# A change to a kernel

A Trainium2 kernel in Tile for eight cores. Each change is traced through the code before it is run; then its result is given, and at the end why.

## The inputs

From the reference program:

~~~python
D_MODEL = 2048
BATCH = 1
SEQ = 256
DEPTH = 2
CHUNK = 64
A_HEADS = 8
A_HEAD_DIM = 128
IDX_HEADS = 16
IDX_DIM = 64
TOPK_MAX = 256
Q_BLOCK = 128
B_HEADS = 16
B_KV_HEADS = 2
B_HEAD_DIM = 64
WINDOW = 128
WIN_CHUNKS = WINDOW // CHUNK
D_FF = 4 * D_MODEL
N_BUCKETS = 32
MAX_DISTANCE = 128
EPS = 1e-6
A_WIDTH = A_HEADS * A_HEAD_DIM
B_WIDTH = B_HEADS * B_HEAD_DIM
B_KV_WIDTH = B_KV_HEADS * B_HEAD_DIM
IN_SPLITS = (A_WIDTH, A_WIDTH, A_WIDTH, IDX_HEADS * IDX_DIM, IDX_DIM, IDX_HEADS, B_WIDTH, B_KV_WIDTH, B_KV_WIDTH)
IN_WIDTH = sum(IN_SPLITS)
kernel_name = "hybrid_dsa_swa_gated_trunk"
_drawn_inputs = setup_float32
def setup_float32(seed: int = 0) -> dict:
    key = jax.random.key(0)
    ks = jax.random.split(key, 13)
    f32 = jnp.float32
    def w(k, shape, fan_in):
        return jax.random.normal(k, shape, f32) * (fan_in ** -0.5)
    return {
        "x": jax.random.normal(ks[0], (BATCH, SEQ, D_MODEL), f32),
        "w_in": w(ks[1], (DEPTH, D_MODEL, IN_WIDTH), D_MODEL),
        "w_gate": w(ks[2], (DEPTH, D_MODEL, 2 * D_MODEL), D_MODEL),
        "w_branch_a": w(ks[3], (DEPTH, A_WIDTH, D_MODEL), A_WIDTH),
        "w_branch_b": w(ks[4], (DEPTH, B_WIDTH, D_MODEL), B_WIDTH),
        "w_out": w(ks[5], (DEPTH, D_MODEL, D_MODEL), D_MODEL),
        "w_up": w(ks[6], (DEPTH, D_MODEL, D_FF), D_MODEL),
        "w_down": w(ks[7], (DEPTH, D_FF, D_MODEL), D_FF),
        "norm_mix": 1.0 + 0.02 * jax.random.normal(ks[8], (DEPTH, D_MODEL), f32),
        "norm_mlp": 1.0 + 0.02 * jax.random.normal(ks[9], (DEPTH, D_MODEL), f32),
        "sinks": 0.5 * jax.random.normal(ks[10], (DEPTH, B_HEADS), f32),
        "rel_bias": 0.1 * jax.random.normal(ks[11], (N_BUCKETS, A_HEADS + B_HEADS), f32),
        "final_norm": 1.0 + 0.02 * jax.random.normal(ks[12], (D_MODEL,), f32),
    }
def setup_float32(seed=0):
    import zlib
    import numpy as np
    out = dict(_drawn_inputs(seed))
    spreads = {}
    factors = {'sinks': 8.0, 'rel_bias': 3.303, 'final_norm': 2.921}
    for name, (base, spread) in spreads.items():
        noise = np.random.default_rng([zlib.crc32(name.encode()), seed]).standard_normal(out[name].shape)
        drawn = base * np.exp(spread * noise) if base else spread * noise
        out[name] = __import__('jax').numpy.asarray(drawn.astype(out[name].dtype))
    for name, factor in factors.items():
        out[name] = (out[name] * factor).astype(out[name].dtype)
    return out
def setup_inputs():
    return {k: jnp.asarray(v).astype(jnp.bfloat16) for k, v in setup_float32(0).items()}
~~~

## The kernel

This version passes the check below.

~~~python
import numpy as np
import concourse.bass as bass
import ml_dtypes
from concourse import mybir
BF = mybir.dt.bfloat16
F32 = mybir.dt.float32
ALU = mybir.AluOpType
ACT = mybir.ActivationFunctionType
AX = mybir.AxisListType
RG = [list(range(8))]
CORES = ("core_a", "core_b", "hbm")
NEG = -1.0e30
TAKEN = -3.0e38
EPS = 1e-6
DEPTH = 2
D = 2048
def input_shard_spec():
    return {
        "w_branch_a": (None, None, CORES),
        "w_branch_b": (None, None, CORES),
        "w_out": (None, None, CORES),
        "w_up": (None, None, CORES),
        "w_down": (None, CORES, None),
        "norm_mlp": (None, CORES),
        "sinks": (None, CORES),
        "final_norm": (CORES,),
    }
def _bucket_onehot():
    rel = np.arange(127, -256, -1)
    n = np.abs(rel)
    large = np.full_like(n, 8)
    for t in (12, 16, 23, 32, 46, 64, 91):
        large += n >= t
    bucket = np.where(n < 8, n, large) + np.where(rel > 0, 16, 0)
    return (bucket[None, :] == np.arange(32)[:, None]).astype(np.float32)
def _admissible():
    c = np.arange(256) // 64
    return np.where(c[None, :] <= c[:, None], 0.0, NEG).astype(np.float32)
STARTUP = (
    "aP1 bP1 aSC bSC aP2a BT aTA aH*6 bP2a aKB bTA xH*6 aP2b xH*2 aS1 xH*2 bP2b aTE aV bV aS1x aS2 bH*2 aS3 bH*2 aG0 bH*2 aE0 "
    "bTE aD1 bG0 aD1x aD2 aD3 bE0 bS1 aG1 bS1x bS2 aE1 bS3 bD1 bG1 bD1x bE1 bD2 bD3 aBR aBX bBR bBX aO1 aO2 bO1 bO2 "
    "aU0 aU1 aU2 aU3 bU0 bU1 bU2 bU3"
)
SECOND = (
    "aN0 aN1 aN2 aN3 bN0 bN1 aM1 bN2 aM2 bN3 aP1 aSC aKB aP2a bM1 aTA aH*4 aP2b bM2 aH*4 aS1 aV aH*4 aS1x aS2 aS3 aG0 aE0 aH*4 "
    "aTE bP1 bSC bP2a aD1 aG1 aD1x aE1 aD2 aD3 bTA bH*2 bP2b bH*4 bS1 bV bH*2 bS1x bH*2 bS2 bS3 bH*2 aBR bH*4 bTE aBX "
    "bG0 bE0 aO1 bD1 bG1 aO2 bD1x bE1 bD2 bD3 aU0 bBR bBX aU1 aU2 bO1 aU3 bO2 aN0 aN1 bU0 aN2 bU1 aN3 bU2 aM1 bU3 aM2 bN0 aM3 "
    "bN1 bN2 bN3 bM1 bM2 bM3"
)
def _tokens(text):
    for t in text.split():
        name, _, n = t.partition("*")
        for _ in range(int(n or 1)):
            if name[0] == "x":
                yield "a" + name[1:]
                yield "b" + name[1:]
            else:
                yield name
def kernel(tc, ins, outs):
    nc = tc.nc
    out = outs[0]
    pid = nc.partition_id()
    bf = ml_dtypes.bfloat16
    def coll(outs, stream):
        outs = outs if isinstance(outs, list) else [outs]
        return tc.collective(replica_groups=RG, shared_outs=outs, sems=len(outs), stream=stream)
    def send(cc, out_ap, in_ap, slot=0, **pattern):
        recv = cc.sems[slot]
        inc = cc.remote_dma_broadcast_einops(out_ap, in_ap, remote_sem=recv, **pattern)
        cc.wait_inc(recv, inc, acquire=[out_ap])
    onehot_d = nc.inline_tensor(_bucket_onehot().astype(bf), name="onehot")
    adm_d = nc.inline_tensor(_admissible(), name="adm")
    ident_d = nc.inline_tensor(np.eye(128, dtype=np.float32), name="identity")
    sel_d = nc.inline_tensor(np.tile(np.eye(16, dtype=np.float32), (8, 8)), name="selsum")
    with (
        tc.sbuf_pool(name="cst", bufs=1) as cst,
        tc.sbuf_pool(name="wts", bufs=1) as wts,
        tc.sbuf_pool(name="wk", bufs=1) as wk,
        tc.psum_pool(name="ps", bufs=1) as ps,
        tc.tile_pool(name="dr", bufs=1, space=bass.MemoryType.DRAM) as dr,
    ):
        wdmas = []
        def wload(out_ap, in_ap):
            inst = nc.sync.dma_start(out=out_ap, in_=in_ap)
            depth = 4 if len(wdmas) < 26 else 3
            if len(wdmas) >= depth:
                tc.add_manual_dep(
                    inst.ins,
                    wdmas[-depth].ins.name,
                    mybir.DependencyInfo(mybir.DependencyClass.Sync, mybir.DependencyReason.DATA),
                    reason="pace weights",
                )
            wdmas.append(inst)
        def mmtile(name):
            return ps.tile([128, 512], F32, tag="mm", bufs=4, name=name)
        def attile(name):
            return ps.tile([128, 512], F32, tag="at", bufs=2, name=name)
        def tptile(name, dt=F32):
            return ps.tile([128, 512 if dt == F32 else 1024], dt, tag="tp", bufs=2, name=name)
        xo = []
        for b in range(2):
            t = wk.tile([128, 256], BF, tag=f"xo{b}", bufs=1, name=f"xo{b}")
            nc.sync.dma_start(out=t[:], in_=ins["x"][0, 128 * b : 128 * b + 128, bass.ds(pid * 256, 256)])
            xo.append(t)
        identf = cst.tile([128, 128], F32, name="identf")
        nc.scalar.dma_start(out=identf[:], in_=ident_d[:, :])
        gsb = cst.tile([128, 8], BF, name="gsb")
        def load_gain_mix(l):
            with nc.allow_non_contiguous_dma("small gains"):
                nc.scalar.dma_start(
                    out=gsb[:, 4 * l : 4 * l + 2], in_=ins["norm_mix"][l, bass.ds(pid * 256, 256)].rearrange("(k p) -> p k", p=128)
                )
        load_gain_mix(0)
        identb = cst.tile([128, 128], BF, name="identb")
        nc.vector.tensor_copy(identb[:], identf[:])
        gs = cst.tile([128, 8], F32, name="gs")
        onesf = cst.tile([128, 128], F32, name="onesf")
        nc.vector.memset(onesf[:], 1.0)
        onesb = cst.tile([128, 128], BF, name="onesb")
        nc.vector.memset(onesb[:], 1.0)
        nhalf = cst.tile([128, 1], F32, name="nhalf")
        nc.vector.memset(nhalf[:], -0.5)
        W = [dict() for _ in range(DEPTH)]
        def krows(ap):
            return ap.rearrange("(k p) c -> p k c", p=128)
        def kload(t, src, pieces):
            n = t.shape[1] // pieces
            for i in range(pieces):
                wload(t[:, n * i : n * i + n, :], krows(src(128 * n * i, 128 * n * i + 128 * n)))
        def load_idx(l):
            w_in = ins["w_in"]
            w = W[l]
            w["ki"] = wts.tile([128, 16, 144], BF, name="wki")
            kload(w["ki"][:, :, 64:144], lambda r0, r1: w_in[l, r0:r1, 4096:4176], 2)
            w["qi"] = wts.tile([128, 16, 128], BF, name="wqi")
            kload(w["qi"], lambda r0, r1: w_in[l, r0:r1, bass.ds(pid * 128 + 3072, 128)], 4)
        def load_att(l):
            w_in = ins["w_in"]
            w = W[l]
            w["tm"] = wts.tile([128, 16, 192], BF, name="wtm")
            for nm, off in (("qa", 0), ("ka", 1024), ("qb", 4176), ("kb", 5200), ("va", 2048)):
                if nm == "kb":
                    w["kb"] = wts.tile([128, 16, 128], BF, name="wkb")
                    kload(w["kb"][:, :, 0:64], lambda r0, r1: w_in[l, r0:r1, bass.ds((pid // 4) * 64 + off, 64)], 2)
                    continue
                if nm == "va":
                    t = w["tm"][:, :, 0:128]
                else:
                    t = w[nm] = wts.tile([128, 16, 128], BF, name="w" + nm)
                kload(t, lambda r0, r1: w_in[l, r0:r1, bass.ds(pid * 128 + off, 128)], 4)
                if l == 0 and nm == "ka":
                    bias_read()
            kload(w["tm"][:, :, 128:192], lambda r0, r1: w_in[l, r0:r1, bass.ds((pid // 4) * 64 + 5328, 64)], 2)
        def load_gate(l):
            w = W[l]
            for nm, off in (("ga", 0), ("gb", 2048)):
                w[nm] = wts.tile([128, 16, 256], BF, name="w" + nm)
                kload(w[nm], lambda r0, r1: ins["w_gate"][l, r0:r1, bass.ds(pid * 256 + off, 256)], 4)
        def load_branch(l):
            w = W[l]
            for nm, key in (("a", "w_branch_a"), ("b", "w_branch_b")):
                w[nm] = wts.tile([128, 8, 256], BF, name="wbr" + nm)
                kload(w[nm], lambda r0, r1: ins[key][l, r0:r1, :], 2)
        def load_out(l):
            w = W[l]
            w["o"] = wts.tile([128, 16, 256], BF, name="wout")
            kload(w["o"], lambda r0, r1: ins["w_out"][l, r0:r1, :], 4)
        def load_up(l):
            W[l]["up"] = []
            for i in range(4):
                t = wts.tile([128, 16, 256], BF, tag="mlp", bufs=8, name=f"wup{i}")
                kload(t, lambda r0, r1: ins["w_up"][l, r0:r1, 256 * i : 256 * i + 256], 4)
                W[l]["up"].append(t)
        def load_dn(l):
            W[l]["dn"] = []
            for i in range(4):
                t = wts.tile([128, 8, 512], BF, tag="mlp", bufs=8, name=f"wdn{i}")
                kload(t, lambda r0, r1: ins["w_down"][l, r0:r1, 512 * i : 512 * i + 512], 4)
                W[l]["dn"].append(t)
        KV = []
        kv = dict(
            kiz=cst.tile([128, 2, 256], BF, name="kiz"),
            kbz=cst.tile([128, 2, 256], BF, name="kbz"),
            ka=cst.tile([128, 256], BF, name="ka"),
            va=[cst.tile([128, 128], BF, name=f"va{b}") for b in range(2)],
            vb=[cst.tile([128, 2, 64], BF, name=f"vb{b}") for b in range(2)],
            vmix=cst.tile([128, 2, 64], BF, name="vmix"),
        )
        KV = [kv, kv]
        def zero_kv(l):
            for nm in ("kiz", "kbz"):
                nc.vector.memset(KV[l][nm][64:128, 0, :], 0.0)
                nc.vector.memset(KV[l][nm][0:64, 1, :], 0.0)
        C = {}
        def consts():
            ohb = wk.tile([32, 383], BF, tag="ohb", bufs=1, name="ohb")
            nc.scalar.dma_start(out=ohb[:], in_=onehot_d[:, :])
            tab = cst.tile([32, 24], BF, name="tab")
            nc.scalar.dma_start(out=tab[:], in_=ins["rel_bias"][:, :])
            C["raw"] = (ohb, tab)
        def consts_late():
            with nc.allow_non_contiguous_dma("small gains"):
                for l in range(2):
                    if l > 0:
                        load_gain_mix(l)
                    nc.scalar.dma_start(
                        out=gsb[:, 4 * l + 2 : 4 * l + 4], in_=ins["norm_mlp"][l, :].rearrange("(k p) -> p k", p=128)
                    )
            small = wk.tile([1, 512], BF, tag="small", bufs=1, name="small")
            nc.scalar.dma_start(out=small[0:1, 0:4], in_=ins["sinks"][:, :].rearrange("(o l) h -> o (l h)", o=1))
            nc.scalar.dma_start(out=small[0:1, 256:512], in_=ins["final_norm"][:].rearrange("(o c) -> o c", o=1))
            C["selsum"] = selsum = cst.tile([128, 128], F32, name="selsum")
            nc.scalar.dma_start(out=selsum[:], in_=sel_d[:, :])
            C["adm"] = []
            for b in range(2):
                t = cst.tile([16, 256], F32, name=f"adm{b}")
                nc.scalar.dma_start(out=t[:], in_=adm_d[bass.ds(pid * 16 + 128 * b, 16), :])
                C["adm"].append(t)
            C["small"] = small
        def consts2():
            ohb, tab = C["raw"]
            tab3 = cst.tile([32, 3], BF, name="tab3")
            nc.vector.tensor_copy(tab3[:, 0:1], tab[:, bass.ds(pid, 1)])
            nc.vector.tensor_copy(tab3[:, 1:3], tab[:, bass.ds(pid * 2 + 8, 2)])
            vps = tptile("vps")
            nc.tensor.matmul(vps[0:3, 0:383], tab3[:], ohb[:], start=True, stop=True)
            vrow = wk.tile([3, 384], BF, tag="vrow", bufs=1, name="vrow")
            nc.vector.tensor_copy(vrow[:, 0:383], vps[0:3, 0:383])
            nc.vector.memset(vrow[:, 383:384], 0.0)
            C["vrow"] = vrow
        def consts3():
            small = C["small"]
            nc.vector.tensor_copy(gs[:, 2:8], gsb[:, 2:8])
            sps = tptile("sps")
            nc.tensor.matmul(sps[:, 0:4], onesb[0:1, :], small[0:1, 0:4], start=True, stop=True)
            C["sink"] = sink = cst.tile([128, 4], F32, name="sink")
            nc.scalar.copy(sink[:], sps[:, 0:4])
            fps = tptile("fps")
            nc.tensor.matmul(fps[:, 0:256], onesb[0:1, :], small[0:1, 256:512], start=True, stop=True)
            C["gfin"] = gfin = cst.tile([128, 256], F32, name="gfin")
            nc.scalar.copy(gfin[:], fps[:, 0:256])
        def bias_write():
            C["BB"] = [cst.tile([128, 2, 128], BF, name=f"BB{b}") for b in range(2)]
            C["vdr"] = vdr = dr.tile([3, 384], BF, name="vdr")
            nc.gpsimd.dma_start(out=vdr[:, :], in_=C["vrow"][:])
        def bias_read():
            vdr = C["vdr"]
            C["rev"] = []
            for i in range(3):
                base = vdr[i : i + 1, 0:1]
                rev = wk.tile([128, 256], BF, tag="rev", bufs=3, name="rev")
                nc.sync.dma_start(out=rev[:], in_=bass.AP(base.tensor, i * 384, [[1, 128], [1, 256]]))
                C["rev"].append(rev)
        def bias_tables():
            G = []
            for i in range(3):
                t = cst.tile([128, 256], BF, name=f"G{i}")
                nc.scalar.copy(t[:], C["rev"][i][:, ::-1])
                G.append(t)
            C["G"] = G
            for b in range(2):
                for h in range(2):
                    t = C["BB"][b]
                    nc.scalar.copy(t[:, h, :], G[1 + h][:, 128:256])
                    if b == 1:
                        nc.scalar.copy(t[0:64, h, 64:128], G[1 + h][0:64, 64:128])
                    else:
                        nc.scalar.activation(t[0:64, h, 64:128], G[1 + h][0:64, 64:128], ACT.Copy, scale=0.0, bias=NEG)
        xres = [cst.tile([128, 2, 128], F32, name=f"xres{b}") for b in range(2)]
        def bc_from(col, b, name):
            diag = wk.tile([128, 128], F32, tag="diag", bufs=2, name="diag")
            nc.vector.tensor_scalar(diag[:], identf[:], col[:], None, op0=ALU.mult)
            p = tptile("bcp")
            nc.tensor.matmul(p[:, 0:128], onesf[:], diag[:], start=True, stop=True)
            t = wk.tile([128, 128], F32, tag=f"{name}{b}", bufs=1, name=name)
            nc.scalar.copy(t[:], p[:, 0:128])
            return t
        def bct(t, n):
            return t[:].unsqueeze(1).to_broadcast([128, n, 128])
        def mean_eps(ss, b):
            ms = wk.tile([128, 1], F32, tag=f"ms{b}", bufs=2, name="ms")
            nc.vector.tensor_scalar(ms[:], ss[:], 1.0 / D, EPS, op0=ALU.mult, op1=ALU.add)
            return ms
        class Chain:
            pass
        def pub_tiles(b):
            return (
                wk.tile([128, 8, 256], BF, tag=f"ev{b}", bufs=3, name="xall"),
                wk.tile([128, 8, 2], BF, tag=f"sall{b}", bufs=2, name="sall"),
            )
        def pub_x(cc, slot, b, ev, gcols, update):
            xsend = wk.tile([128, 256], BF, tag=f"xsend{b}", bufs=1, name="xsend")
            for j in range(2):
                update(j)
                nc.vector.tensor_scalar(
                    xsend[:, 128 * j : 128 * j + 128], xres[b][:, j, :], gcols[:, j : j + 1], None, op0=ALU.mult
                )
            send(cc, ev[:], xsend[:], slot, repeat="R p f -> S p R f")
            sq = wk.tile([128, 2, 128], BF, tag=f"xsq{b}", bufs=1, name="xsq")
            nc.scalar.activation(sq[:], xres[b][:], ACT.Square)
            return sq
        def pub_s(cc, slot, b, sall, sq):
            sp = tptile("sqp")
            for j in range(2):
                nc.tensor.matmul(sp[:, 0:1], sq[:, j, :], onesb[:, 0:1], start=j == 0, stop=j == 1)
            ssend = wk.tile([128, 2], BF, tag=f"sqsend{b}", bufs=1, name="sqsend")
            nc.vector.tensor_copy(ssend[:, 0:1], sp[:, 0:1])
            nc.vector.tensor_tensor(out=ssend[:, 1:2], in0=sp[:, 0:1], in1=ssend[:, 0:1], op=ALU.subtract)
            send(cc, sall[:], ssend[:], slot, repeat="R p f -> S p R f")
        def first_exchange():
            tiles = [pub_tiles(b) for b in range(2)]
            with coll([t[:] for pair in tiles for t in pair], "s0") as cc:
                sqs = []
                for b in range(2):
                    tp = tptile("xrt", BF)
                    for j in range(2):
                        nc.tensor.transpose(tp[:, 128 * j : 128 * j + 128], xo[b][:, 128 * j : 128 * j + 128], identb[:])
                    sqs.append(
                        pub_x(
                            cc, 2 * b, b, tiles[b][0], gs[:, 0:2],
                            lambda j: nc.vector.tensor_copy(xres[b][:, j, :], tp[:, 128 * j : 128 * j + 128]),
                        )
                    )
                for b in range(2):
                    pub_s(cc, 2 * b + 1, b, tiles[b][1], sqs[b])
            return tiles
        def xslice(ev, kt):
            return ev[:, kt // 2, 128 * (kt % 2) : 128 * (kt % 2) + 128]
        def sumsq(sall, b):
            ss = wk.tile([128, 1], F32, tag=f"ss{b}", bufs=2, name="ss")
            nc.vector.tensor_reduce(ss[:], sall, axis=AX.XY, op=ALU.add)
            return ss
        def chain(b):
            nk = 128 * (b + 1)
            tok = slice(128 * b, 128 * b + 128)
            ev, sall = first[b]
            for l in range(DEPTH):
                last = l == DEPTH - 1
                w, kv = W[l], KV[l]
                x = ev
                def tcols(p, dst, wt):
                    for kt in range(16):
                        nc.tensor.matmul(
                            p[:, 128 * dst : 128 * dst + 128], wt[:, kt, 0:128], xslice(x, kt), start=kt == 0, stop=kt == 15
                        )
                if b == 0:
                    nc.vector.tensor_copy(w["ki"][:, :, 0:64], w["ki"][:, :, 64:128])
                ss = sumsq(sall[:], b)
                ms = mean_eps(ss, b)
                rstd = wk.tile([128, 1], F32, tag=f"rstd{b}", bufs=1, name="rstd")
                nc.gpsimd.tensor_tensor(out=rstd[:], in0=ms[:], in1=nhalf[:], op=ALU.pow)
                pA = mmtile("pA")
                tcols(pA, 0, w["ki"])
                tcols(pA, 1, w["qi"])
                qi = wk.tile([128, 128], BF, tag=f"qi{b}", bufs=1, name="qi")
                nc.scalar.copy(qi[:], pA[:, 128:256])
                rbc = bc_from(rstd, b, "rbc")
                for kt in range(16):
                    nc.tensor.matmul(
                        pA[:, 256:272], xslice(x, kt), w["ki"][:, kt, 128:144], start=kt == 0, stop=kt == 15
                    )
                for h in range(2):
                    r = slice(64 * h, 64 * h + 64)
                    nc.vector.tensor_tensor(out=kv["kiz"][r, h, tok], in0=pA[r, 0:128], in1=rbc[r, :], op=ALU.mult)
                w2 = wk.tile([128, 2], F32, tag=f"w2{b}", bufs=1, name="w2")
                nc.vector.tensor_copy(w2[:], pA[:, bass.ds(pid * 2 + 256, 2)])
                if b == 1:
                    load_after("idx", l)
                yield "P1"
                def values():
                    pT = mmtile("pT")
                    for kt in range(16):
                        nc.tensor.matmul(pT[:, 0:192], xslice(x, kt), w["tm"][:, kt, :], start=kt == 0, stop=kt == 15)
                    nc.scalar.activation(kv["va"][b][:], pT[:, 0:128], ACT.Copy, scale=rstd[:])
                    for h in range(2):
                        nc.scalar.activation(kv["vb"][b][:, h, :], pT[:, 128:192], ACT.Copy, scale=rstd[:])
                    if b == 1:
                        nc.gpsimd.tensor_copy(kv["vmix"][0:64], kv["vb"][1][0:64])
                        nc.gpsimd.tensor_copy(kv["vmix"][64:128], kv["vb"][0][64:128])
                def scores():
                    srecv = wk.tile([128, nk], F32, tag=f"srecv{b}", bufs=1, name="srecv")
                    with coll(srecv[:], f"s{b}") as cc:
                        psc = attile("psc")
                        for h in range(2):
                            nc.tensor.matmul(
                                psc[:, 256 * h : 256 * h + nk], qi[:], kv["kiz"][:, h, 0:nk], start=True, stop=True
                            )
                        s0 = wk.tile([128, nk], F32, tag="scr", bufs=5, name="s0")
                        nc.vector.tensor_scalar(s0[:], psc[:, 0:nk], 0.0, w2[:, 0:1], op0=ALU.max, op1=ALU.mult)
                        r1 = wk.tile([128, nk], F32, tag="scr", bufs=5, name="r1")
                        nc.scalar.activation(r1[:], psc[:, 256 : 256 + nk], ACT.Relu)
                        ssend = wk.tile([128, nk], F32, tag=f"ssend{b}", bufs=1, name="ssend")
                        nc.vector.scalar_tensor_tensor(ssend[:], r1[:], w2[:, 1:2], s0[:], op0=ALU.mult, op1=ALU.add)
                        send(cc, srecv[:], ssend[:], rearrange="R (S a) c -> S (R a) c")
                    return srecv
                def top_a(srecv):
                    pss = attile("pss")
                    nc.tensor.matmul(pss[:, 0:nk], C["selsum"][:], srecv[:], start=True, stop=True)
                    wkt = wk.tile([16, nk], F32, tag=f"topk{b}", bufs=1, name="topk")
                    nc.vector.tensor_tensor(out=wkt[:], in0=pss[0:16, 0:nk], in1=C["adm"][b][:, 0:nk], op=ALU.add)
                    return wkt
                def top_b(wkt):
                    mask = wk.tile([128, nk], BF, tag=f"mask{b}", bufs=1, name="mask")
                    with coll(mask[:], f"s{b}") as cc:
                        msend = wk.tile([16, nk], BF, tag=f"msend{b}", bufs=1, name="msend")
                        nc.vector.tensor_scalar(msend[:], wkt[:], -2.0e38, NEG, op0=ALU.is_gt, op1=ALU.mult)
                        send(cc, mask[:], msend[:], repeat="R a c -> S (R a) c")
                    gm = wk.tile([128, nk], BF, tag=f"gm{b}", bufs=1, name="gm")
                    return mask, gm
                def gate_part(i):
                    nm = ("ga", "gb")[i]
                    pG = mmtile("pG")
                    for j in range(2):
                        for kt in range(16):
                            nc.tensor.matmul(
                                pG[:, 128 * j : 128 * j + 128],
                                w[nm][:, kt, 128 * j : 128 * j + 128],
                                xslice(x, kt),
                                start=kt == 0,
                                stop=kt == 15,
                            )
                    return pG
                def gate_evict(i, pG):
                    zr = wk.tile([128, 2, 128], BF, tag="scr", bufs=5, name="zr")
                    nc.vector.tensor_tensor(
                        out=zr[:], in0=pG[:, 0:256].rearrange("p (k t) -> p k t", k=2), in1=bct(rbc, 2), op=ALU.mult
                    )
                    nc.scalar.activation(
                        gt[:, 256 * i : 256 * i + 256], zr[:].rearrange("p k t -> p (k t)"), ACT.Tanh, scale=0.5
                    )
                def attproj(i):
                    pB = mmtile("pB")
                    if i == 0:
                        tcols(pB, 0, w["qa"])
                        tcols(pB, 1, w["ka"])
                        nc.vector.scalar_tensor_tensor(qa[:], pB[:, 0:128], 128.0**-0.5, rbc[:], op0=ALU.mult, op1=ALU.mult)
                        nc.vector.tensor_tensor(out=kv["ka"][:, tok], in0=pB[:, 128:256], in1=rbc[:], op=ALU.mult)
                    else:
                        tcols(pB, 0, w["qb"])
                        tcols(pB, 1, w["kb"])
                        nc.vector.scalar_tensor_tensor(qb[:], pB[:, 0:128], 64.0**-0.5, rbc[:], op0=ALU.mult, op1=ALU.mult)
                        for h in range(2):
                            r = slice(64 * h, 64 * h + 64)
                            nc.vector.tensor_tensor(out=kv["kbz"][r, h, tok], in0=pB[r, 128:256], in1=rbc[r, :], op=ALU.mult)
                def swa1():
                    pl = attile("pl")
                    if b == 0:
                        for h in range(2):
                            nc.tensor.matmul(
                                pl[:, 128 * h : 128 * h + 128], qb[:], kv["kbz"][:, h, 0:128], start=True, stop=True
                            )
                    else:
                        for h in range(2):
                            c = 128 * h
                            nc.tensor.matmul(pl[0:64, c : c + 64], qb[:, 0:64], kv["kbz"][:, h, 128:192], start=True, stop=True)
                            nc.tensor.matmul(pl[0:64, c + 64 : c + 128], qb[:, 0:64], kv["kbz"][:, h, 64:128], start=True, stop=True)
                            nc.tensor.matmul(pl[64:128, c : c + 128], qb[:, 64:128], kv["kbz"][:, h, 128:256], start=True, stop=True)
                    L = wk.tile([128, 2, 128], F32, tag="scr", bufs=5, name="Lb")
                    nc.vector.tensor_tensor(
                        out=L[:], in0=pl[:, 0:256].rearrange("p (h k) -> p h k", h=2), in1=C["BB"][b][:], op=ALU.add
                    )
                    mx = wk.tile([128, 2], F32, tag=f"mx{b}", bufs=1, name="mx")
                    nc.vector.tensor_reduce(mx[:], L[:], axis=AX.X, op=ALU.max)
                    sk = C["sink"][:, 2 * l : 2 * l + 2]
                    nc.vector.tensor_tensor(out=mx[:], in0=mx[:], in1=sk, op=ALU.max)
                    nm = wk.tile([128, 2], F32, tag=f"nm{b}", bufs=1, name="nm")
                    nc.vector.tensor_scalar(nm[:], mx[:], -1.0, None, op0=ALU.mult)
                    Pb = wk.tile([128, 2, 128], BF, tag=f"Pb{b}", bufs=1, name="Pb")
                    sm = wk.tile([128, 2], F32, tag=f"sm{b}", bufs=1, name="sm")
                    for h in range(2):
                        nc.scalar.activation(
                            Pb[:, h, :], L[:, h, :], ACT.Exp, bias=nm[:, h : h + 1], accum_out=sm[:, h : h + 1]
                        )
                    ds = wk.tile([128, 2], F32, tag=f"ds{b}", bufs=1, name="ds")
                    nc.vector.tensor_tensor(out=ds[:], in0=sk, in1=mx[:], op=ALU.subtract)
                    es = wk.tile([128, 2], F32, tag=f"es{b}", bufs=1, name="es")
                    nc.scalar.activation(es[:], ds[:], ACT.Exp)
                    return Pb, sm, es
                def swa1x(Pb, sm, es):
                    nc.vector.tensor_tensor(out=sm[:], in0=sm[:], in1=es[:], op=ALU.add)
                    nc.vector.reciprocal(sm[:], sm[:])
                    for h in range(2):
                        nc.vector.tensor_scalar(Pb[:, h, :], Pb[:, h, :], sm[:, h : h + 1], None, op0=ALU.mult)
                    return Pb
                def swa2(Pb):
                    tpb = tptile("tpb", BF)
                    for h in range(2):
                        nc.tensor.transpose(tpb[:, 128 * h : 128 * h + 128], Pb[:, h, :], identb[:])
                    PT = wk.tile([128, 256], BF, tag=f"PTb{b}", bufs=1, name="PTb")
                    nc.vector.tensor_copy(PT[:], tpb[:, 0:256])
                    return PT
                def swa3(PT):
                    po = attile("pob")
                    if b == 0:
                        for h in range(2):
                            nc.tensor.matmul(
                                po[:, 128 * h : 128 * h + 128], kv["vb"][0][:].rearrange("p a d -> p (a d)"),
                                PT[:, 128 * h : 128 * h + 128], start=True, stop=True,
                            )
                    else:
                        for h in range(2):
                            for cc, v in ((0, kv["vmix"]), (1, kv["vb"][1])):
                                c = 128 * h + 64 * cc
                                nc.tensor.matmul(
                                    po[:, c : c + 64], v[:].rearrange("p a d -> p (a d)"), PT[:, c : c + 64], start=True, stop=True
                                )
                    for h in range(2):
                        r = slice(64 * h, 64 * h + 64)
                        nc.scalar.copy(osend[r, 128:256], po[r, 128 * h : 128 * h + 128])
                def dsa1(mask, gm):
                    nc.vector.tensor_tensor(out=gm[:], in0=mask[:], in1=C["G"][0][:, 256 - nk : 256], op=ALU.add)
                    pa = attile("pa")
                    nc.tensor.matmul(pa[:, 0:nk], qa[:], kv["ka"][:, 0:nk], start=True, stop=True)
                    nL = wk.tile([128, nk], F32, tag="scr", bufs=5, name="nL")
                    nmx = wk.tile([128, 1], F32, tag=f"nmx{b}", bufs=1, name="nmx")
                    nc.vector.tensor_tensor_reduce(
                        out=nL[:], in0=pa[:, 0:nk], in1=gm[:], scale=-1.0, scalar=3.0e38, op0=ALU.add, op1=ALU.min,
                        accum_out=nmx[:],
                    )
                    Pa = wk.tile([128, nk], BF, tag=f"Pa{b}", bufs=1, name="Pa")
                    sa = wk.tile([128, 1], F32, tag=f"sa{b}", bufs=1, name="sa")
                    nc.scalar.activation(Pa[:], nL[:], ACT.Exp, bias=nmx[:], scale=-1.0, accum_out=sa[:])
                    return Pa, sa
                def dsa1x(Pa, sa):
                    nc.vector.reciprocal(sa[:], sa[:])
                    nc.vector.tensor_scalar(Pa[:], Pa[:], sa[:], None, op0=ALU.mult)
                    return Pa
                def dsa2(Pa):
                    tpa = tptile("tpa", BF)
                    for j in range(b + 1):
                        nc.tensor.transpose(tpa[:, 128 * j : 128 * j + 128], Pa[:, 128 * j : 128 * j + 128], identb[:])
                    PTa = wk.tile([128, nk], BF, tag=f"PTa{b}", bufs=1, name="PTa")
                    nc.vector.tensor_copy(PTa[:], tpa[:, 0:nk])
                    return PTa
                def dsa3(PTa):
                    ev = wk.tile([128, 8, 256], BF, tag=f"ev{b}", bufs=3, name="oall")
                    with coll(ev[:, :, 0:256], f"s{b}") as cc:
                        poa = attile("poa")
                        for j in range(b + 1):
                            nc.tensor.matmul(
                                poa[:, 0:128], kv["va"][j][:], PTa[:, 128 * j : 128 * j + 128], start=j == 0, stop=j == b
                            )
                        nc.scalar.copy(osend[:, 0:128], poa[:, 0:128])
                        send(cc, ev[:, :, 0:256], osend[:], repeat="R p f -> S p R f")
                    return ev
                qa = wk.tile([128, 128], BF, tag=f"qa{b}", bufs=1, name="qa")
                qb = wk.tile([128, 128], BF, tag=f"qb{b}", bufs=1, name="qb")
                gt = wk.tile([128, 512], BF, tag=f"gt{b}", bufs=1, name="gt")
                osend = wk.tile([128, 256], BF, tag=f"osend{b}", bufs=1, name="osend")
                subs = {}
                def strand_top():
                    s = scores()
                    yield "SC"
                    t = top_a(s)
                    yield "TA"
                    for r in range(8):
                        m8 = wk.tile([16, 8], F32, tag=f"m8{b}", bufs=2, name="m8")
                        nc.vector.max(m8[:], t[:])
                        yield "H"
                        nc.vector.match_replace(t[:], m8[:], t[:], TAKEN)
                        yield "H"
                    subs["mask"] = top_b(t)
                    yield "TE"
                    pend = dsa1(*subs["mask"])
                    yield "D1"
                    Pa = dsa1x(*pend)
                    yield "D1x"
                    PTa = dsa2(Pa)
                    yield "D2"
                    subs["o"] = dsa3(PTa)
                    yield "D3"
                def strand_swa():
                    attproj(0)
                    yield "P2a"
                    attproj(1)
                    yield "P2b"
                    pend = swa1()
                    yield "S1"
                    Pb = swa1x(*pend)
                    yield "S1x"
                    PT = swa2(Pb)
                    yield "S2"
                    swa3(PT)
                    yield "S3"
                def strand_val():
                    values()
                    if b == 1:
                        load_after("att", l)
                    yield "V"
                def strand_dup():
                    if b == 0:
                        nc.scalar.copy(w["kb"][:, :, 64:128], w["kb"][:, :, 0:64])
                    yield "KB"
                def strand_gate():
                    for i in range(2):
                        pG = gate_part(i)
                        if b == 1 and i == 1:
                            load_after("gate", l)
                        yield f"G{i}"
                        gate_evict(i, pG)
                        yield f"E{i}"
                for strand in (strand_top(), strand_swa(), strand_gate(), strand_val(), strand_dup()):
                    strands[b].append(strand)
                yield "FORK"
                o = subs["o"]
                ev = wk.tile([128, 8, 256], BF, tag=f"ev{b}", bufs=3, name="mall")
                pm = mmtile("pm")
                for i, nm in ((1, "b"), (0, "a")):
                    for j in range(2):
                        for k in range(8):
                            nc.tensor.matmul(
                                pm[:, 256 * i + 128 * j : 256 * i + 128 * j + 128],
                                w[nm][:, k, 128 * j : 128 * j + 128],
                                o[:, k, 128 * i : 128 * i + 128],
                                start=k == 0,
                                stop=k == 7,
                            )
                yield "BR"
                with coll(ev[:, :, 0:256], f"s{b}") as cc:
                    ma = wk.tile([128, 256], F32, tag="scr", bufs=5, name="ma")
                    mb = wk.tile([128, 256], F32, tag="scr", bufs=5, name="mb")
                    nc.vector.scalar_tensor_tensor(mb[:], gt[:, 256:512], 1.0, pm[:, 256:512], op0=ALU.add, op1=ALU.mult)
                    nc.vector.scalar_tensor_tensor(ma[:], gt[:, 0:256], 1.0, pm[:, 0:256], op0=ALU.add, op1=ALU.mult)
                    msend = wk.tile([128, 256], BF, tag=f"mgsend{b}", bufs=1, name="mgsend")
                    nc.vector.tensor_tensor(out=msend[:], in0=ma[:], in1=mb[:], op=ALU.add)
                    send(cc, ev[:, :, 0:256], msend[:], repeat="R p f -> S p R f")
                if b == 1:
                    load_after("branch", l)
                yield "BX"
                x2, sall = pub_tiles(b)
                with coll([x2[:], sall[:]], f"s{b}") as cc:
                    px = mmtile("px")
                    for j in range(2):
                        for kt in range(16):
                            nc.tensor.matmul(
                                px[:, 128 * j : 128 * j + 128],
                                w["o"][:, kt, 128 * j : 128 * j + 128],
                                xslice(ev, kt),
                                start=kt == 0,
                                stop=kt == 15,
                            )
                    sq = pub_x(
                        cc, 0, b, x2, gs[:, 4 * l + 2 : 4 * l + 4],
                        lambda j: nc.vector.scalar_tensor_tensor(
                            xres[b][:, j, :], px[:, 128 * j : 128 * j + 128], 0.5, xres[b][:, j, :], op0=ALU.mult, op1=ALU.add
                        ),
                    )
                    if b == 1:
                        load_after("out", l)
                    yield "O1"
                    pub_s(cc, 1, b, sall, sq)
                yield "O2"
                u = wk.tile([128, 8, 128], BF, tag=f"u{b}", bufs=1, name="u")
                for i in range(4):
                    pu = mmtile("pu")
                    for cidx in range(2):
                        for kt in range(16):
                            nc.tensor.matmul(
                                pu[:, 128 * cidx : 128 * cidx + 128],
                                w["up"][i][:, kt, 128 * cidx : 128 * cidx + 128],
                                xslice(x2, kt),
                                start=kt == 0,
                                stop=kt == 15,
                            )
                    if i == 1:
                        ms = mean_eps(sumsq(sall[:], b), b)
                        r2 = wk.tile([128, 1], F32, tag=f"r2{b}", bufs=1, name="r2")
                        nc.vector.reciprocal(r2[:], ms[:])
                        if not last:
                            r2bc = bc_from(r2, b, "r2bc")
                        else:
                            tp = tptile("xtp2")
                            for j in range(2):
                                nc.tensor.transpose(tp[:, 128 * j : 128 * j + 128], xres[b][:, j, :], identf[:])
                            xtok = wk.tile([128, 256], F32, tag=f"xtok{b}", bufs=1, name="xtok")
                            nc.scalar.copy(xtok[:], tp[:, 0:256])
                    ru = wk.tile([128, 256], BF, tag="ru", bufs=2, name="ru")
                    nc.scalar.activation(ru[:], pu[:, 0:256], ACT.Relu)
                    nc.vector.tensor_tensor(
                        out=u[:, 2 * i : 2 * i + 2, :].rearrange("p c t -> p (c t)"), in0=ru[:], in1=ru[:], op=ALU.mult
                    )
                    if b == 1 and i == 3:
                        load_after("up", l)
                    yield f"U{i}"
                dsend = wk.tile([128, 2, 1024], BF, tag="dsend", bufs=1, name="dsend")
                def down(i):
                    half, base = i // 2, 4 * (i % 2)
                    pd = mmtile("pd")
                    for cidx in range(4):
                        owner = base + cidx
                        col = 256 * (owner % 2) + 128 * half
                        for k in range(8):
                            nc.tensor.matmul(
                                pd[:, 128 * cidx : 128 * cidx + 128],
                                w["dn"][owner // 2][:, k, col : col + 128],
                                u[:, k, :],
                                start=k == 0,
                                stop=k == 7,
                            )
                    nc.scalar.copy(dsend[:, half, 128 * base : 128 * base + 512], pd[:])
                ev = wk.tile([128, 2, 8, 128], BF, tag=f"ev{b}", bufs=3, name="dall")
                for i in range(4):
                    if i % 2 == 0:
                        down(i)
                    else:
                        half = i // 2
                        with coll(ev[:, half], f"{'st'[half]}{b}") as cc:
                            down(i)
                            send(cc, ev[:, half], dsend[:, half, :], rearrange="R p (S f) -> S p R f")
                    if b == 1 and i == 3:
                        load_after("dn", l)
                    yield f"N{i}"
                if not last:
                    dall = ev
                    ev, sall = pub_tiles(b)
                    with coll([ev[:], sall[:]], f"s{b}") as cc:
                        py = mmtile("py")
                        for j in range(2):
                            for r in range(8):
                                nc.tensor.matmul(
                                    py[:, 128 * j : 128 * j + 128], identb[:], dall[:, j, r, :], start=r == 0, stop=r == 7
                                )
                        def update(j):
                            t = wk.tile([128, 128], F32, tag="scr", bufs=5, name="yt")
                            nc.vector.tensor_tensor(out=t[:], in0=py[:, 128 * j : 128 * j + 128], in1=r2bc[:], op=ALU.mult)
                            nc.vector.tensor_tensor(out=xres[b][:, j, :], in0=xres[b][:, j, :], in1=t[:], op=ALU.add)
                        sq = pub_x(cc, 0, b, ev, gs[:, 4:6], update)
                        yield "M1"
                        pub_s(cc, 1, b, sall, sq)
                    yield "M2"
                    continue
                py = mmtile("py")
                for j in range(2):
                    for r in range(8):
                        nc.tensor.matmul(
                            py[:, 128 * j : 128 * j + 128], ev[:, j, r, :], identb[:],
                            start=r == 0, stop=r == 7,
                        )
                yield "M1"
                fe = wk.tile([128, 8, 258], BF, tag=f"ev{b}", bufs=3, name="fall")
                with coll(fe[:], f"s{b}") as cc:
                    xf = wk.tile([128, 256], F32, tag="scr", bufs=5, name="xf")
                    nc.vector.scalar_tensor_tensor(xf[:], py[:, 0:256], r2[:], xtok[:], op0=ALU.mult, op1=ALU.add)
                    fsend = wk.tile([128, 258], BF, tag=f"fsend", bufs=1, name="fsend")
                    sq = wk.tile([128, 256], BF, tag="scr", bufs=5, name="fsq")
                    fss = wk.tile([128, 1], F32, tag="fss", bufs=1, name="fss")
                    nc.scalar.activation(sq[:], xf[:], ACT.Square, accum_out=fss[:])
                    nc.vector.tensor_tensor(out=fsend[:, 0:256], in0=xf[:], in1=C["gfin"][:], op=ALU.mult)
                    nc.vector.tensor_copy(fsend[:, 256:257], fss[:])
                    nc.vector.tensor_tensor(out=fsend[:, 257:258], in0=fss[:], in1=fsend[:, 256:257], op=ALU.subtract)
                    send(cc, fe[:], fsend[:], repeat="R p f -> S p R f")
                yield "M2"
                ms = mean_eps(sumsq(fe[:, :, 256:258], b), b)
                rf = wk.tile([128, 1], F32, tag=f"rstd{b}", bufs=1, name="rf")
                nc.gpsimd.tensor_tensor(out=rf[:], in0=ms[:], in1=nhalf[:], op=ALU.pow)
                ot = wk.tile([128, 8, 256], BF, tag="dsend", bufs=1, name="ot")
                rows = out[0, 128 * b : 128 * b + 128, :]
                nc.vector.tensor_scalar(ot[:, 0:4], fe[:, 0:4, 0:256], rf[:], None, op0=ALU.mult)
                nc.sync.dma_start(out=rows[:, 0:1024], in_=ot[:, 0:4].rearrange("p r c -> p (r c)"))
                if b == 0:
                    nc.vector.tensor_scalar(ot[:, 4:8], fe[:, 4:8, 0:256], rf[:], None, op0=ALU.mult)
                    nc.sync.dma_start(out=rows[:, 1024:2048], in_=ot[:, 4:8].rearrange("p r c -> p (r c)"))
                else:
                    nc.vector.tensor_scalar(ot[:, 4:6], fe[:, 4:6, 0:256], rf[:], None, op0=ALU.mult)
                    nc.scalar.activation(ot[:, 6:8], fe[:, 6:8, 0:256], ACT.Copy, scale=rf[:])
                    nc.scalar.dma_start(out=rows[:, 1024:2048], in_=ot[:, 4:8].rearrange("p r c -> p (r c)"))
                yield "M3"
        def load_after(what, l):
            if l + 1 < DEPTH:
                LOADS[what](l + 1)
        LOADS = dict(idx=load_idx, att=load_att, gate=load_gate, branch=load_branch, out=load_out, up=load_up, dn=load_dn)
        strands = [[], []]
        chains = [chain(0), chain(1)]
        STRAND_OF = {}
        for i, names in enumerate(
            ("SC TA H TE D1 D1x D2 D3", "P2a P2b S1 S1x S2 S3", "G0 E0 G1 E1", "V", "KB")
        ):
            for n in names.split():
                STRAND_OF[n] = i
        def advance(token):
            b, name = "ab".index(token[0]), token[1:]
            if name in STRAND_OF:
                if not strands[b]:
                    assert next(chains[b]) == "FORK"
                g = strands[b][STRAND_OF[name]]
            else:
                if name == "BR":
                    for s in strands[b]:
                        assert next(s, None) in (None, "KB")
                    strands[b].clear()
                g = chains[b]
            got = next(g)
            assert got == name, (token, got)
        with tc.manual_schedule(
            engines={
                mybir.EngineType.PE,
                mybir.EngineType.Activation,
                mybir.EngineType.DVE,
                mybir.EngineType.Pool,
                mybir.EngineType.SP,
            }
        ):
            consts()
            nc.vector.tensor_copy(gs[:, 0:2], gsb[:, 0:2])
            first = first_exchange()
            consts2()
            consts_late()
            bias_write()
            zero_kv(0)
            load_idx(0)
            load_att(0)
            load_gate(0)
            load_branch(0)
            load_out(0)
            load_up(0)
            load_dn(0)
            for token in _tokens(STARTUP):
                if token == "BT":
                    bias_tables()
                    continue
                advance(token)
                if token == "bSC":
                    consts3()
            for token in _tokens(SECOND):
                advance(token)
~~~

## The check

Each version is built for the chip and then run in the instruction-level simulator with its race detector on. The run must end, and the outputs must be finite and agree with the reference within bounds. A version can fail by a data race, a semaphore race, a deadlock, NaN or inf, wrong values, a read of memory that it has not written, or a refusal by the build. The simulator fills memory that was never written with NaN and refuses most reads of bytes that still belong to an earlier tile. Tile gives a tile its slot at its first write; tiles of one tag take their slots in the order in which the code first writes them, while other ready work may be reordered; a deadlock over slots is found when the kernel is built.

## Change 1, to the kernel above

~~~diff
--- before.py
+++ after.py
@@ -37,15 +37,15 @@
     c = np.arange(256) // 64
     return np.where(c[None, :] <= c[:, None], 0.0, NEG).astype(np.float32)
 STARTUP = (
-    "aP1 bP1 aSC bSC aP2a BT aTA aH*6 bP2a aKB bTA xH*6 aP2b xH*2 aS1 xH*2 bP2b aTE aV bV aS1x aS2 bH*2 aS3 bH*2 aG0 bH*2 aE0 "
-    "bTE aD1 bG0 aD1x aD2 aD3 bE0 bS1 aG1 bS1x bS2 aE1 bS3 bD1 bG1 bD1x bE1 bD2 bD3 aBR aBX bBR bBX aO1 aO2 bO1 bO2 "
-    "aU0 aU1 aU2 aU3 bU0 bU1 bU2 bU3"
+    "aP1 aSC bP1 aTA bSC aH*3 aKB aH*4 aP2a BT bTA aH bH aH bH aH bH aH bH bP2a bH aH*2 bH aH bH*2 aP2b bH aH bH*2 "
+    "aH bH bP2b aS1 aTE bH*4 aS1x aD1 aV bTE bV bS1 aG0 aS2 bG0 aD1x aD2 aS3 bS1x aD3 aE0 bD1 bE0 bS2 bD1x aG1 bD2 "
+    "bS3 aE1 bD3 aBR bG1 aBX bE1 bBR bBX aO1 aO2 bO1 aU0 bO2 aU1 aU2 bU0 aU3 bU1 bU2 bU3 aN0 aN1 aN2 aN3 bN0 bN1 "
 )
 SECOND = (
-    "aN0 aN1 aN2 aN3 bN0 bN1 aM1 bN2 aM2 bN3 aP1 aSC aKB aP2a bM1 aTA aH*4 aP2b bM2 aH*4 aS1 aV aH*4 aS1x aS2 aS3 aG0 aE0 aH*4 "
-    "aTE bP1 bSC bP2a aD1 aG1 aD1x aE1 aD2 aD3 bTA bH*2 bP2b bH*4 bS1 bV bH*2 bS1x bH*2 bS2 bS3 bH*2 aBR bH*4 bTE aBX "
-    "bG0 bE0 aO1 bD1 bG1 aO2 bD1x bE1 bD2 bD3 aU0 bBR bBX aU1 aU2 bO1 aU3 bO2 aN0 aN1 bU0 aN2 bU1 aN3 bU2 aM1 bU3 aM2 bN0 aM3 "
-    "bN1 bN2 bN3 bM1 bM2 bM3"
+    "aM1 bN2 aM2 bN3 aP1 aSC bM1 aP2a aTA aH*4 aKB bM2 aH*6 aP2b aH bP1 aS1 aH*2 bP2a bSC aH*3 bP2b aV aS1x aTE bS1 "
+    "bTA bH aG0 bH aD1 bH*2 aD1x aS2 bG0 bH aD2 aS3 bH aD3 bH*3 bV bH*2 aE0 bH*5 bTE aG1 aE1 aBR bS1x aBX bS2 bS3 "
+    "bD1 bE0 bD1x bD2 bD3 aO1 bG1 bE1 aO2 bBR bBX aU0 aU1 bO1 aU2 aU3 bO2 bU0 bU1 aN0 bU2 bU3 aN1 bN0 aN2 aN3 bN1 "
+    "bN2 bN3 aM1 aM2 bM1 bM2 aM3 bM3 "
 )
 def _tokens(text):
     for t in text.split():
~~~

### Trace

1. The diff, hunk by hunk.
 - `STARTUP` is rewritten: same kind of tokens, other order, and `aN0 aN1 aN2 aN3 bN0 bN1` now close it.
 - `SECOND` is rewritten: it now begins at `aM1`, and its tail ends `... aN0 bU2 bU3 aN1 bN0 aN2 aN3 bN1 bN2 bN3 aM1 aM2 bM1 bM2 aM3 bM3`.
 - No tile, shape, pool, tag or stream is edited. What moves is the order in which tiles of shared tags are written: `mm` (4), `at` (2), `tp` (2), `scr` (5), `dsend` (1), the `bufs=1` weights, and the single `kv` set that both layers share.

2. Do the token counts fit the generators? `strand_top` yields `H` 16 times.
 - `STARTUP`, chain a: 3+4, then 4 interleaved (11), 2 (13), 1 (14), 1 (15), 1 (16), then `aTE`.
 - `STARTUP`, chain b: 4, 5, 6, 8, 9, 11, 12, then `bH*4` makes 16 before `bTE`.
 - `SECOND`, chain a: 4+6+1+2+3 = 16 before `aTE`.
 - `SECOND`, chain b: 1+1+2+1+1+3+2+5 = 16 before `bTE`.
 - At `BR` every strand must be finished: `assert next(s, None) in (None, "KB")`. Before `aBR` in `STARTUP` stand aD3, aS3, aE1, aV and aKB. Before `bBR` stand bD3, bS3, bE1 and bV, and the unused `KB` strand is allowed. `SECOND` has the same set before each BR.
 - The asserts hold.

3. Are the constants ready? `aTA` now precedes `bSC`, after which `consts3()` runs. `top_a` uses `C["selsum"]` and `C["adm"]`, both set in `consts_late()` before any token. `C["sink"]` comes from `consts3()` and is first used at `aS1`, later. `BT` needs `C["rev"]`, set in `load_att(0)`, and comes before aS1 and aD1. This closes.

4. Does chain b read keys and values after chain a writes them?
 - Layer 0: aP1 comes before bSC (`kv["kiz"][:, h, 0:nk]`), aP2a before bD1, aP2b before bS1, aV before bV (`vmix` takes `vb[0]`), and aKB before aP2b.
 - Layer 1: aP1 and bP1 before bSC, aP2b before bS1, aV before bV, aKB before aP2b.
 - Layer 1's overwrites (aP1 in `SECOND`) come after every layer 0 reader in b, the last being bD3 and bS3 in `STARTUP`.
 - Ordering is sound.

5. Do the layer 1 weight loads wait on readers that come later in the code? `load_after("att", 0)` is in bV. Its tiles are read by aKB, aP2a, aP2b, bP2a, bP2b, aV and bV, all at or before it. For `gate` at bG1, aG1 precedes. `branch` at bBX follows aBR and bBR. `out` at bO1 follows aO1. `up` at bU3 follows aU3. `dn` at bN3 follows aN3. The SP order of loads (idx, att, gate, branch, out, up, dn) is unchanged. This closes.

6. Can PSUM tag `mm` run out? Only pG (G to E), pm (BR to BX) and the last layer's py (M1 to M2) stay open across tokens.
 - `STARTUP`: aG0 and bG0 are open together, then closed; aBR and bG1 are open together, then closed. At most two.
 - `SECOND`: aG0, bG0 and bV's pT come in sequence; aE0 closes aG0; then aG1, aE1, aBR, aBX. Counted as a ring, aG0 = 0, bG0 = 1, pT = 2, aG1 = 3, aBR = 0 (freed at aE0), and aO1 = 1 comes after bE0. Fits.
 - `at` and `tp` tiles are all written and read within one token.

7. Does tag `scr` hold a tile across tokens? s0 and r1 live in SC, zr in E, Lb in S1, nL in D1, ma and mb in BX, yt in M1, xf and fsq in M2. Each closes in its own token.

8. Collective blocks held open across a yield: O1 to O2 and M1 to M2. Between `aO1` and `aO2` in `SECOND` stand bG1 and bE1; between `bM1` and `bM2` stand aP2a, aTA, H and aKB; in `STARTUP` only aU0 stands inside bO1/bO2. None of these opens a collective. Closed.

9. Tag `dsend`: `dsend = wk.tile([128, 2, 1024], BF, tag="dsend", bufs=1, name="dsend")`. The tag has no `{b}`, so both chains and the later `ot` share one slot. Lifetime in one chain: first written by N0's `nc.scalar.copy(dsend[:, half, 128 * base : 128 * base + 512], pd[:])`; half 0 is sent in N1; half 1 is written in N2 and N3 and sent in N3. Release therefore needs N3's send.
 - Layer 0: `aN0 aN1 aN2 aN3 bN0 bN1`, then `bN2`, `bN3`. Chain a's tile is finished before b's first write. Fine.
 - Layer 1: `aN0 bU2 bU3 aN1 bN0 aN2 aN3`. Here b's first write stands between a's N1 and N2.

10. What does bN0 wait for in layer 1? Its ACT copy writes a new `dsend` tile, and the only slot belongs to a's tile until the send in `aN3` has read `dsend[:, 1, :]`. That half is filled by the ACT copies of aN2 and aN3. The body runs under `tc.manual_schedule(engines={... Activation ...})`, so ACT takes its work in the written order: bN0's copy, then aN2's, then aN3's. The Trainium skill states that the ScalarE queue is strict FIFO. bN0's copy waits for aN3's send, the send waits for aN3's copy, and that copy stands behind bN0's on the same queue. The cycle closes on one engine.

11. Could the old order have had the same overlap and survived? It ran `aM2 bN0 aM3 bN1 bN2 bN3`, where `ot` in aM3 asks for the same slot while b's dsend is open. But `ot` is first written by `nc.vector.tensor_scalar`, on DVE, while bN1 to bN3 need PE, the ACT copies and the send, with no DVE compute in `down`. DVE merely waits there, so nothing closes a circle. The old order kept bN0 after aN3 throughout. The new overlap differs because waiter and needed work share ACT.

12. Could another slot or engine save it? `bufs=1` gives no second slot, and `down` always evicts with `nc.scalar.copy`. The split tile `dsend[:, half]` does not help either, as release is per tile.

13. Remaining tail: `bM1 bM2 aM3 bM3` writes `ot` after both dsend tiles, and `fsend` goes a then b. No further fault.

14. Weighing: tokens, constants, keys, weights and PSUM close. The `dsend` cycle in layer 1 is certain on every schedule that keeps ACT in written order, and it is a slot deadlock, found when the kernel is built, before any value is computed. The forecast is a deadlock at `bN0`, between `aN1` and `aN2`.

Verdict before the run: it deadlocks (chance of passing: 3 in 100).

### Result

The version deadlocked.

~~~text
concourse.bass_interp.DeadlockException: Deadlock detected!
Tile dsend_3292 (needed by I-3327, InstTensorCopy from kernel.py::700) is waiting for a slot of tag 'dsend' (without tag= or offset=, a tile's tag is its name) of pool 'wk' (bufs=1); all of that tag's slots are held by dsend_3146.
Tile pd_3438 (needed by I-3439, InstMatmult from kernel.py::693) is waiting for a slot of tag 'mm' of pool 'ps' (bufs=4); all of that tag's slots are held by pd_3294, pd_3328, pd_3364, pd_3402.
If the tiles on a line above must be live at the same time, raise bufs= for their tag or give some of them another tag.
Core 0, ins I-3361, InstTensorCopy from kernel.py::700 deadlocked waiting for instruction I-3327, InstTensorCopy from kernel.py::700 to start in instruction I-3361
Core 0, ins I-3397, InstTensorCopy from kernel.py::700 deadlocked waiting for instruction I-3361, InstTensorCopy from kernel.py::700 to start in instruction I-3397
Core 0, ins I-3398, InstRemoteDMABroadcastHostgenTriggerAnt from kernel.py::69 deadlocked waiting for instruction I-3361, InstTensorCopy from kernel.py::700 to complete in instruction I-3398
Core 0, ins I-3398, InstRemoteDMABroadcastHostgenTriggerAnt from kernel.py::69 deadlocked waiting for instruction I-3397, InstTensorCopy from kernel.py::700 to complete in instruction I-3398
Core 0, ins I-3399, InstRemoteWaitInc from kernel.py::70 deadlocked waiting for instruction I-3398, InstRemoteDMABroadcastHostgenTriggerAnt from kernel.py::69 to complete in instruction I-3399
Core 0, ins I-3400, InstRemoteDMABroadcastHostgenTriggerAnt from kernel.py::707 deadlocked waiting for instruction I-3399, InstRemoteWaitInc from kernel.py::70 to start in instruction I-3400
Core 0, ins I-3401, InstRegisterAlu from kernel.py::707 deadlocked waiting for instruction I-3400, InstRemoteDMABroadcastHostgenTriggerAnt from kernel.py::707 to start in instruction I-3401
[cut]
~~~

## Trying a fix

Steps 9 and 10 found this fault. I-3327 is `bN0`'s copy, which needs `dsend_3292` while `dsend_3146`, chain a's, holds the slot; I-3361 and I-3397 are the copies of `aN2` and `aN3`, and I-3398 is the send. `bN0` must follow `aN3`.

~~~diff
--- before.py
+++ after.py
@@ -45,5 +45,5 @@
     "aM1 bN2 aM2 bN3 aP1 aSC bM1 aP2a aTA aH*4 aKB bM2 aH*6 aP2b aH bP1 aS1 aH*2 bP2a bSC aH*3 bP2b aV aS1x aTE bS1 "
     "bTA bH aG0 bH aD1 bH*2 aD1x aS2 bG0 bH aD2 aS3 bH aD3 bH*3 bV bH*2 aE0 bH*5 bTE aG1 aE1 aBR bS1x aBX bS2 bS3 "
-    "bD1 bE0 bD1x bD2 bD3 aO1 bG1 bE1 aO2 bBR bBX aU0 aU1 bO1 aU2 aU3 bO2 bU0 bU1 aN0 bU2 bU3 aN1 bN0 aN2 aN3 bN1 "
+    "bD1 bE0 bD1x bD2 bD3 aO1 bG1 bE1 aO2 bBR bBX aU0 aU1 bO1 aU2 aU3 bO2 bU0 bU1 aN0 bU2 bU3 aN1 aN2 aN3 bN0 bN1 "
     "bN2 bN3 aM1 aM2 bM1 bM2 aM3 bM3 "
 )
~~~

With `aN2 aN3` ahead of `bN0`, every copy and send of chain a's `dsend` precedes the copy that needs its slot, so the circle is open. Both `ot` tiles come after `bN3`. No space is added and each chain keeps its token order. The four `pd` tiles named for `mm` then drain in order. A second fault hidden behind the deadlock, such as a race in the reordered exchanges, remains possible but no printed order points to one. Chance of passing: 91 in 100.

The patched version passed the check.

The pass confirms that `bN0` behind `aN3` opens the circle; the patched version was not run on a chip. The patch cures the fault for the check and leaves the rest of change 1's order in place. It gives up `bN0`'s place between `aN1` and `aN2`. A tag `dsend{b}` at both the `dsend` tile and `ot` is another place to mend, for 4096 more bytes per partition; whether they fit was not tested.

## Why change 1 failed

The rule comes from the code: a tile of a `bufs=1` tag holds the slot until its last read or write is done (here the send in N3), so another chain's first write must not precede, on an engine kept in written order, work that this last access needs. The tag `dsend` has no `{b}`, so both chains fall under it. Before the change every `bN0` came after `aN3` in both layers, which protected these lines.

On a chip. The build stops while the instructions are being ordered, so no program exists and nothing reaches a chip.

The trace in hindsight. The forecast was right, by the true cause. Steps 9 and 10 decided it.

The recounts agree: 16 `H` per chain and layer, at most two `mm` tiles open across tokens in `STARTUP`.

Step 11 took for granted that nothing chain b's sends need stands behind aM3's waiting DVE and SP work. Which queue issues a send is not printed, so that rested on a guess; the old order's pass bears it out. Step 8's list was incomplete: it left out bN2 between `aM1` and `aM2`, and aU2 and aU3 between `bO1` and `bO2` in `SECOND`. None of these opens a collective, so its conclusion stands, and the patched version, which keeps those stretches, passed. Step 1's list of shared tags left out `ru` (`bufs=2`), whose tiles now alternate between the chains in a new order; each is written and read within one `U` token, so this has no part in the fault.

To carry over. When a hand-written schedule is reordered, list each `bufs=1` tag without a per-chain suffix and trace its tile from first write to last reader. Another chain's first write must not come between them on the in-order engine that has still to finish the first tile.
